# A change to a kernel

A Trainium2 kernel in raw Bass. Each change is traced through the code before it is run; then its result is given, and at the end why.

## The inputs

From the reference program:

~~~python
D_MODEL = 1024
BATCH = 1
SEQ = 256
DEPTH = 1
RET_HEADS = 4
RET_DK = 128
RET_DV = 256
RET_CHUNK = 128
ROPE_BASE = 10000.0
ATT_PATTERNS = ((128, 1), (512, 4), (2048, 16))
ATT_GROUPS = 3
ATT_HEADS_PER_GROUP = 4
ATT_HEADS = ATT_GROUPS * ATT_HEADS_PER_GROUP
ATT_DH = 128
ATT_QBLOCK = 128
REL_BUCKETS = 32
REL_MAX_EXACT = REL_BUCKETS // 2
REL_MAX_DIST = 2048
N_EXPERTS = 32
TOP_K = 4
D_EXPERT = D_MODEL
SWIGLU_LIMIT = 7.0
SWIGLU_ALPHA = 1.702
MOE_BLOCK = 128
EPS = 1e-6
GN_EPS = 1e-5
RET_QK_W = RET_HEADS * RET_DK
RET_V_W = RET_HEADS * RET_DV
ATT_W = ATT_HEADS * ATT_DH
ATT_OUT_W = ATT_HEADS_PER_GROUP * ATT_DH
IN_SPLITS = (RET_QK_W, RET_QK_W, RET_V_W, RET_V_W, ATT_W, ATT_W, ATT_W, D_MODEL, D_MODEL)
IN_W = 9728
DEPTH_2 = 2
N_MIXERS = 2
HEAD_DIM = 64
N_MIX_HEADS = 12
W_MIX = N_MIX_HEADS * HEAD_DIM
N_MEM_HEADS = 4
W_MEM = N_MEM_HEADS * HEAD_DIM
N_MEM = 256
GMLP_CHUNK = 128
MOBA_BLOCK = 256
MOBA_TOPK = 3
MOBA_Q_BLOCK = 64
LN_EPS = 1e-5
def setup_inputs(seed=0):
    out = dict(first_inputs(seed))
    for name, value in second_inputs(seed + 1).items():
        if name != "x":
            out[name + "_2"] = value
    return out
def setup_inputs(seed=0):
    import zlib
    import numpy as np
    out = dict(_drawn_inputs(seed))
    spreads = {}
    factors = {'g_mix': 4.208,
     'rel_bias': 5.609,
     'g_ffn': 3.565,
     'b_router': 5.51,
     'b_mlp1': 8.0,
     'b_mlp2': 45.157,
     'g_final': 2.715,
     'a_ln_v_g_2': 89.906,
     'a_ln_v_b_2': 91.574,
     'a_b_s_2': 8.948,
     'mem_2': 2.758,
     'w_mem_kv_2': 2.694}
    for name, (base, spread) in spreads.items():
        noise = np.random.default_rng([zlib.crc32(name.encode()), seed]).standard_normal(out[name].shape)
        drawn = base * np.exp(spread * noise) if base else spread * noise
        out[name] = __import__('jax').numpy.asarray(drawn.astype(out[name].dtype))
    for name, factor in factors.items():
        out[name] = (out[name] * factor).astype(out[name].dtype)
    return out
~~~

## The kernel

This version passes the check below. Parts that the changes do not touch are left out, as marked.

~~~python
import math
from contextlib import ExitStack
import numpy as np
import concourse.bass as bass
from concourse import mybir
FP32 = mybir.dt.float32
F32R = mybir.dt.float32r
I32 = mybir.dt.int32
ALU = mybir.AluOpType
ACT = mybir.ActivationFunctionType
AX = mybir.AxisListType
P = 128
S = 256
T = S // P
D = 1024
KC = D // P
N = 512
# ... lines 18 to 28 left out
HEADS, DH = 12, 64
# ... lines 30 to 34 left out
SLOT = 2048
RING = 12
BANKS = 8
WIDE = 256
UNIT = SLOT // 2
BUFFERS = 4
# ... lines 41 to 70 left out
    half = RDK // 2
# ... lines 72 to 90 left out
class Job:
    def __init__(self, name, by, slots, units):
        self.name, self.by, self.slots, self.units = name, by, slots, units
        self.index = self.bank = self.freed = self.before = self.hi = None
        self.apart = False
class Jobs:
    def __init__(self, banks):
        self.banks, self.turn = list(banks), 0
        self.list, self.by_name, self.counts, self.last_in = [], {}, {"act": 0, "dve": 0}, {}
        self.jobs = self.highs = self.parts = self.taken = 0
        self.slots, self.units, self.released, self.raw_released = [], [], {}, {}
        self.takes = {}
    def _slot(self, kind, src):
# ... lines 104 to 108 left out
        parts = 2 if kind == "wide" else -(-k * n // UNIT)
        new = list(range(len(self.units), len(self.units) + parts))
        for part in range(parts):
# ... lines 112 to 115 left out
    def rows(self, w, col, n=N):
        per = SLOT // n
# ... lines 118 to 121 left out
    def raw(self, src):
        return [self._slot("raw", src)]
    def add(self, name, by, slots=(), bank=None, high=False):
        job = Job(name, by, list(slots), [u for q in slots for u in self.slots[q][2]])
        job.index = self.jobs
        self.jobs += 1
        if bank is None:
            bank = self.banks[self.turn % len(self.banks)]
            self.turn += 1
        job.bank, job.before = bank, self.last_in.get(bank)
        self.last_in[bank] = job
        self.counts[by] += 1
        job.freed = self.counts[by]
        if high:
            self.highs += 1
            job.hi = self.highs
        self.list.append(job)
        self.by_name[name] = job
        self._release(job)
        return job
# ... lines 142 to 150 stand in the diff
        self.raw_released[slots[-1]] = ("taken", self.taken)
    def _release(self, job):
        for u in job.units[:-1]:
            if u not in self.released:
                self.parts += 1
                self.released[u] = ("part", self.parts)
        if job.units:
            self.released[job.units[-1]] = ("full", job.index + 1)
        for q in job.slots:
            if self.slots[q][0] == "raw":
                if q == job.slots[-1]:
                    self.raw_released[q] = ("full", job.index + 1)
# ... lines 163 to 165 left out
    def full(self, name):
        return self.by_name[name].index + 1
    def sequence(self):
        passed = 0
        head = [n for n, job in enumerate(self.list) if 0 in job.units][0]
        def split(u):
            yield "split", u
            for job in self.takes.get(u, ()):
                yield "take", job
        raw = [n for n, job in enumerate(self.list[:head]) if job.slots]
        start = raw[-1] if raw else head - 1
        for n, job in enumerate(self.list):
# ... lines 178 to 184 stand in the diff
                shared = len(job.units) - BUFFERS
                if job.name[-1] == "0":
                    before = job.units[:shared]
                else:
                    before, after = job.units[shared:-1], job.units[-1:]
            for part in (before, after):
                for u in part:
                    if u == passed:
                        passed += 1
                        if u + BUFFERS < len(self.units):
                            yield from split(u + BUFFERS)
                if part is before and job.index is not None:
                    yield "job", job
class Stream:
    def __init__(self, nc, sem, jobs, ring, ring_slots, high, low):
        self.nc, self.jobs, self.ring, self.ring_slots, self.high, self.low = nc, jobs, ring, ring_slots, high, low
        self.full, self.part, self.taken = sem("full"), sem("part_done"), sem("slot_taken")
        self.freed = {"act": sem("freed_by_act"), "dve": sem("freed_by_dve")}
        self.slot_here = [sem(f"slot_here{k}") for k in range(ring_slots)]
        self.hi_ready, self.lo_ready = sem("hi_ready"), sem("lo_ready")
    def wait_tensor(self, eng, release):
        which, n = release
        eng.wait_ge({"full": self.full, "part": self.part, "taken": self.taken}[which], n)
    def wait_freed(self, eng, name):
        job = self.jobs.by_name[name]
        eng.wait_ge(self.freed[job.by], job.freed)
    def wait_here(self, eng, q):
        eng.wait_ge(self.slot_here[q % self.ring_slots], 16 * (q // self.ring_slots + 1))
    def load(self, sp, q):
        kind, src, _ = self.jobs.slots[q]
        if q >= self.ring_slots:
            old = q - self.ring_slots
            if self.jobs.slots[old][0] == "raw":
                self.wait_tensor(sp, self.jobs.raw_released[old])
            else:
                sp.wait_ge(self.lo_ready, self.jobs.slots[old][2][-1] + 1)
        k, n = src.shape[1], src.shape[2]
        at = (q % self.ring_slots) * SLOT
        sp.dma_start(self.ring[:, at:at + k * n].rearrange("p (k n) -> p k n", n=n), src).then_inc(self.slot_here[q % self.ring_slots], 16)
    def views(self, u):
        q, part, chunks, n = self.jobs.units[u]
        at = (q % self.ring_slots) * SLOT
        if self.jobs.slots[q][0] == "wide":
            raw = self.ring[:, at:at + SLOT].rearrange("p (k n) -> p k n", k=KC)[:, :, P * part:P * part + P]
            return raw, *(b[:, u % BUFFERS, :].rearrange("p (k n) -> p k n", k=KC) for b in (self.high, self.low))
        raw = self.ring[:, at + UNIT * part:at + UNIT * part + chunks * n]
        return raw, self.high[:, u % BUFFERS, 0:chunks * n], self.low[:, u % BUFFERS, 0:chunks * n]
    def split_high(self, act, u):
        raw, hi, _ = self.views(u)
        self.wait_here(act, self.jobs.units[u][0])
        if u >= BUFFERS:
            self.wait_tensor(act, self.jobs.released[u - BUFFERS])
        self.nc.scalar.copy(hi, raw).then_inc(self.hi_ready, 1)
    def split_low(self, dve, u):
        raw, hi, lo = self.views(u)
        dve.wait_ge(self.hi_ready, u + 1)
        self.nc.vector.tensor_tensor(lo, raw, hi.bitcast(FP32), ALU.subtract).then_inc(self.lo_ready, 1)
    def start(self, pe, job):
        if job.before is not None:
            pe.wait_ge(self.freed[job.before.by], job.before.freed)
    def natural(self, pe, jobs, outs, xh, xl, ready=None):
        units = jobs[0].units
# ... lines 247 to 251 left out
        per = self.jobs.units[units[0]][2]
        for u, tiles, final in passes:
# ... lines 254 to 268 left out
            if final and u != units[-1]:
                last.then_inc(self.part, 1)
    def transposed(self, pe, job, bank, xh, xl):
        for a, u in enumerate(job.units):
# ... lines 273 to 279 left out
            last.then_inc(self.full if u == job.units[-1] else self.part, 1)
# ... lines 281 to 302 left out
def mixer(nc, M, A, scratch):
    x_sb, bank, small = M["x"], M["bank"], M["small"]
    ctx = ExitStack()
    RING_MIX = 4
    base = M["base"]
    arena = ctx.enter_context(nc.sbuf_tensor("mixer_arena", [P, 18944], FP32))
    M = dict(M, mixer=ctx.enter_context(nc.sbuf_tensor("mixer_consts", [P, TABLE_W["mixer"]], FP32)))
    ring = ctx.enter_context(nc.sbuf_tensor("mixer_ring", [P, RING_MIX * SLOT], FP32))
    high = ctx.enter_context(nc.sbuf_tensor("mixer_w_hi", [P, BUFFERS, UNIT], F32R))
    low = ctx.enter_context(nc.sbuf_tensor("mixer_w_lo", [P, BUFFERS, UNIT], F32R))
    xh = ctx.enter_context(nc.sbuf_tensor("mixer_x_hi", [P, 2 * KC, S], F32R))
    xl = ctx.enter_context(nc.sbuf_tensor("mixer_x_lo", [P, 2 * KC, S], F32R))
    rows_mod = free(base, 0, 4, D)
# ... lines 316 to 323 left out
    rv = free(arena, 4096, T, D)
    sig = free(arena, 4096, T, D)
    rg = free(arena, 6144, T, D)
    akT = free(arena, 8192, AG * AH, S)
    g_ffn_row = free(arena, 8192, D)
    nT = free(arena, 11264, KC, S)
    hT = free(arena, 0, KC, S)
    av = free(arena, 11264, T, AG * AH * ADH)
    probsT = free(arena, 14336, 2, 2 * AG, P)
    tab = arena[0:AH, 14336:14336 + AG * TAB].rearrange("p (g n) -> p g n", g=AG)
    sT = free(arena, 14336, 2, 2, P)
# ... lines 335 to 341 stand in the diff
    negmax, mx2, lsum, rsum = small[:, 80:82], free(small, 84, 2, 2), free(small, 88, 2, 2), small[:, 92:94]
    rows16, b12 = arena[0:4 * KC, 4096:4096 + P], M["b12"]
    columns = free(small, 96, 3 * KC)
    g_col, shift_b, scale_b = columns[:, 0:KC], columns[:, KC:2 * KC], columns[:, 2 * KC:3 * KC]
    shift, scale, scale_1 = (free(small, 120 + KC * n, KC) for n in range(3))
# ... lines 347 to 354 stand in the diff
            g, j = ada_left.pop(0)
            ada_piece(g, j)
            if j == 3:
                jobs.add(f"ada{g}", "dve", bank=BANKS - 1)
    jobs.add("cT", "act")
    for g in range(AG):
        jobs.add(f"tab{g}", "act")
    for t in range(T):
        for half in range(2):
# ... lines 364 to 372 stand in the diff
    for n in range(2):
        for t in range(T):
            jobs.add(f"rT{n}{t}", "act")
# ... lines 376 to 378 left out
    units = [(h, t) for h in range(RH) for t in range(T)]
# ... lines 380 to 383 left out
    for what, col in (("aq", 3072), ("ak", 4608)):
# ... lines 385 to 399 left out
    for u in range(len(units) + 1):
# ... lines 401 to 408 left out
        if filler:
            for _ in range(2 if u == 1 else 1):
                name, by, w, col = filler.pop(0)
                jobs.pair(name, by, jobs.rows(w, col))
# ... lines 413 to 426 stand in the diff
    for half in range(2):
        jobs.pair(f"wo{half}", "dve", jobs.rows(A["w_o"][0], N * half))
    with ctx:
        def sem(name):
            return ctx.enter_context(nc.semaphore("mix_" + name))
        stream = Stream(nc, sem, jobs, ring, RING_MIX, high, low)
        full, freed_by_act, freed_by_dve = stream.full, stream.freed["act"], stream.freed["dve"]
        wait_freed, xh_ready, ga_applied = stream.wait_freed, sem("xh_ready"), sem("ga_applied")
        const_here, table_here, x_here, tiny_here, rel_here = sem("const_here"), sem("table_here"), sem("x_here"), sem("tiny_here"), sem("rel_here")
        columns_ready, hx_high, hx_low, scale_ready, h_value = sem("columns_ready"), sem("hx_high"), sem("hx_low"), sem("scale_ready"), sem("h_value")
# ... lines 437 to 444 left out
        def high_places(job, b, parts=None):
            parts = xh if parts is None else parts
# ... lines 447 to 454 left out
        def _(sp):
            sp.dma_start(rows16[0:KC, :], A["c"][0].rearrange("(k p) -> k p", p=P)).then_inc(tiny_here, 16)
            sp.dma_start(rows16[KC:2 * KC, :], A["g_mix"][0].rearrange("(k p) -> k p", p=P)).then_inc(tiny_here, 16)
            sp.dma_start(rows16[2 * KC:4 * KC, :], A["b_ada"][0, 0:2 * D].rearrange("(k p) -> k p", p=P)).then_inc(tiny_here, 16)
            sp.dma_start(M["common"][:, :], A["table_common"]).then_inc(const_here, 16)
            sp.dma_start(x_sb[:, :, :], A["x"][0].rearrange("(t p) d -> p t d", p=P)).then_inc(x_here, 16)
            for q in range(len(jobs.slots)):
                stream.load(sp, q)
                if q == 8:
                    sp.dma_start(M["mixer"][:, :], A["table_mixer"]).then_inc(table_here, 16)
                    sp.dma_start(M["b12"][:, :], A["b_ada"][0].rearrange("(k n) -> k n", n=N)).then_inc(table_here, 16)
        @block.gpsimd
        def _(pool):
# ... lines 468 to 473 left out
            pool.wait_ge(hx_low, KC)
# ... lines 475 to 478 left out
            pool.dma_start(g_ffn_row.unsqueeze(1), A["g_ffn"][0:1, :].partition_broadcast(P)).then_inc(ffn_row_here, 16)
            pool.wait_ge(ffn_row_here, 16)
        @block.scalar
        def _(act):
# ... lines 483 to 488 left out
            for what, job in jobs.sequence():
                if what == "split":
                    stream.split_high(act, job)
# ... lines 492 to 496 left out
                if job.hi:
                    act.wait_ge(full, job.index + 1)
                    dst, src = high_places(job, b)
# ... lines 500 to 510 stand in the diff
                        nc.scalar.activation(M["var8"], M["var8"], ACT.Sqrt).then_inc(ret_root_ready, 1)
                    continue
                if name == "tab0":
# ... lines 514 to 517 left out
                if name == "cT":
                    nc.scalar.copy(columns, b[:, KC:4 * KC]).then_inc(columns_ready, 1)
                    last = nc.scalar.activation(cs, b[:, 0:KC], ACT.Silu)
                elif name.startswith("nT"):
                    t, half = int(name[2]), int(name[3])
                    last = nc.scalar.copy(nT[:, 4 * half:4 * half + 4, P * t:P * t + P], b.rearrange("p (k s) -> p k s", k=4))
# ... lines 524 to 532 stand in the diff
                elif name.startswith("rT"):
                    n, t = int(name[2]), int(name[3])
                    last = nc.scalar.copy(qkT[:, n, :, P * t:P * t + P], b.rearrange("p (h s) -> p h s", h=RH))
                elif name.startswith("rg"):
# ... lines 537 to 541 left out
                elif name.startswith("ak"):
                    n = int(name[2:])
                    last = nc.scalar.copy(akT[:, 2 * n:2 * n + 2, :], b.rearrange("p (a s) -> p a s", a=2))
# ... lines 545 to 555 left out
                elif name[:2] in ("sa", "sb"):
                    u = int(name[2:])
                    h, t = units[u]
                    w, part = P * (t + 1), "ab".index(name[1])
# ... lines 560 to 569 left out
        def _(dve):
            step = Chain(dve, dve_step)
            wait_freed(dve, "cT")
            dve.wait_ge(squares_ready, T)
            nc.vector.tensor_scalar(rstd, sumsq, 1.0 / D, EPS, ALU.mult, ALU.add).then_inc(mean_ready, 1)
# ... lines 575 to 577 left out
            for t in range(T):
                nc.vector.tensor_scalar(hnat[:, t, :], x_sb[:, t, :], rstd[:, t:t + 1], None, ALU.mult).then_inc(h_ready, 1)
            dve.wait_ge(columns_ready, 1)
            step.mark(nc.vector.tensor_scalar(scale_1, scale_b, 1.0, None, ALU.add))
            wait_freed(dve, "cT")
            cos, sin = const(M, "cos", T, 64), const(M, "sin", T, 64)
            decay = const(M, "decay", 2, RH, P)
            def divide(u):
# ... lines 586 to 590 left out
                nc.vector.tensor_scalar(pr, pr, rsum[:, u % 2:u % 2 + 1], None, ALU.mult).then_inc(probs_ready, 1)
            def take(job):
                g, j = int(job.name[3]), int(job.name[5])
                at = (job.slots[0] % RING_MIX) * SLOT
                stream.wait_here(dve, job.slots[0])
                for k in range(2):
                    rows, c = ring[:, at + D * k:at + D * k + D], cs[:, 2 * j + k:2 * j + k + 1]
                    if j + k == 0:
                        if g > 2:
                            dve.wait_ge(full, jobs.full(f"ada{g - 1}"))
                        step(nc.vector.tensor_scalar(ada_sums[g], rows, c, None, ALU.mult))
                        continue
                    if k == 0:
                        dve.wait_ge(stream.taken, job.freed - 1)
# ... lines 605 to 607 left out
                    else:
                        ins.then_inc(stream.taken, 1)
            for what, job in jobs.sequence():
# ... lines 611 to 618 left out
                if job.hi:
                    dve.wait_ge(full, job.index + 1)
                    dve.wait_ge(xh_ready, job.hi)
                    dst, src = high_places(job, b, xl)
                    nc.vector.tensor_tensor(dst, src, high_places(job, b)[0].bitcast(FP32), ALU.subtract).then_inc(freed_by_dve, 1)
# ... lines 624 to 626 left out
                if job.by != "dve":
                    if name[:2] == "ga":
                        half, t = int(name[2]), int(name[4])
                        cols = slice(N * half, N * half + N)
                        wait_freed(dve, f"ro{half}t{t}")
                        wait_freed(dve, name)
                        nc.vector.tensor_tensor(m1[:, t, cols], m1[:, t, cols], sig[:, t, cols], ALU.mult).then_inc(ga_applied, 1)
                    if name[:2] == "sb":
                        u = int(name[2:])
                        w = P * (units[u][1] + 1)
                        ba = bank[jobs.by_name[f"sa{u}"].bank].rearrange("p (g k) -> p g k", k=S)[:, :, 0:w]
                        dve.wait_ge(full, jobs.full(name))
                        step.mark(nc.vector.tensor_reduce(mx2[:, u % 2, 0:1], ba, AX.XY, ALU.max))
                        step(nc.vector.tensor_reduce(mx2[:, u % 2, 1:2], b[:, 0:w], AX.X, ALU.max))
                        nc.vector.tensor_reduce(negmax[:, u % 2:u % 2 + 1], mx2[:, u % 2, :], AX.X, ALU.max, negate=True).then_inc(max_ready, 1)
                        if u < 2:
                            divide(u)
# ... lines 644 to 652 stand in the diff
                    step.sync()
                    nc.vector.tensor_tensor(scale_1, b[:, 0:KC], scale_1, ALU.add).then_inc(freed_by_dve, 1)
# ... lines 655 to 681 stand in the diff
                    dve.wait_ge(full, job.index + 1)
                    if T * i + t:
                        dve.wait_ge(rot_ready, T * i + t)
                    else:
# ... lines 686 to 688 left out
                    c1 = cos[:, t, :].unsqueeze(1).to_broadcast([P, RH, 64])
                    s1 = sin[:, t, :].unsqueeze(1).to_broadcast([P, RH, 64])
                    lo, hi = rot[:, t, i, :, 0:64], rot[:, t, i, :, 64:128]
                    step.mark(nc.vector.tensor_tensor(lo, v[:, :, 0:64], c1, ALU.mult))
                    step.mark(nc.vector.tensor_tensor(hi, v[:, :, 0:64], s1, ALU.mult))
                    step.mark(nc.vector.tensor_tensor(rtmp[:, 0], v[:, :, 64:128], s1, ALU.mult))
                    nc.vector.tensor_tensor(rtmp[:, 1], v[:, :, 64:128], c1, ALU.mult).then_inc(freed_by_dve, 1)
                    step.sync()
                    dve.wait_ge(freed_by_dve, job.freed)
# ... lines 698 to 700 left out
                if name.startswith("rs"):
# ... lines 702 to 705 left out
                    nc.vector.tensor_tensor(sT[:, u % 2, 0:t + 1, :], src, decay[:, 0:t + 1, h, :], ALU.mult).then_inc(freed_by_dve, 1)
                    continue
                if name.startswith("ry"):
# ... lines 709 to 714 left out
                    nc.vector.tensor_copy(ynat[:, t, RDV * h:RDV * h + RDV], b[:, 0:RDV]).then_inc(freed_by_dve, 1)
                    if u == 7:
                        step.sync()
                        dve.wait_ge(freed_by_dve, job.freed)
# ... lines 719 to 722 left out
                        for v, (h, t) in enumerate(units):
                            y = ynat[:, t, RDV * h:RDV * h + RDV]
                            step.mark(nc.vector.tensor_scalar(y, y, M["mv8"][:, v, 0:1], M["var8"][:, v:v + 1], ALU.subtract, ALU.mult))
                        step.sync()
                        for t in range(T):
                            nc.vector.tensor_tensor(rg[:, t, :], rg[:, t, :], ynat[:, t, :], ALU.mult).then_inc(ret_ready, 1)
                    continue
                half, t = int(name[2]), int(name[4])
                cols = slice(N * half, N * half + N)
                dve.wait_ge(full, job.index + 1)
                if name.startswith("to"):
                    wait_freed(dve, f"gb{half}t{t}")
                    nc.vector.tensor_tensor(sig[:, t, cols], sig[:, t, cols], b, ALU.mult).then_inc(freed_by_dve, 1)
                    dve.wait_ge(freed_by_dve, job.freed)
# ... lines 737 to 743 stand in the diff
                    nc.vector.tensor_tensor(x_sb[:, t, cols], x_sb[:, t, cols], sig[:, t, cols], ALU.add).then_inc(x_ready, 1)
            dve.wait_ge(x_ready, 2 * T)
        @block.tensor
        def _(pe):
            ones, anti = const(M, "ones"), const(M, "anti")
            pe.wait_ge(const_here, 16)
            pe.wait_ge(tiny_here, 48)
            def bias_of(b, n, width):
                pick = ident[0:12, n:n + 1].to_broadcast([12, width])
                return nc.tensor.matmul(b, pick, b12[:, :], start=False, stop=True)
# ... lines 754 to 759 stand in the diff
                    continue
                stream.start(pe, job)
                if name == "cT":
                    last = nc.tensor.transpose(b[:, 0:4 * KC], rows16[:, :], ident[0:4 * KC, 0:4 * KC])
                elif name.startswith("tab"):
                    g = int(name[3:])
                    if g == 0:
                        pe.wait_ge(rel_ready, 1)
                        pe.wait_ge(rel_here, 32)
# ... lines 769 to 791 stand in the diff
                        pe.wait_ge(h_ready, t + 1)
                    else:
                        pe.wait_ge(merged_ready, 2 * T)
                    src = hnat if name[0] == "n" else m1
                    for k in range(4):
                        last = nc.tensor.transpose(b[:, P * k:P * k + P], src[:, t, N * half + P * k:N * half + P * k + P], ident)
                elif name.startswith("rT"):
                    i, t = int(name[2]), int(name[3])
                    pe.wait_ge(rot_ready, T * i + t + 1)
                    for h in range(RH):
                        last = nc.tensor.transpose(b[:, P * h:P * h + P], rot[:, t, i, h, :], ident)
# ... lines 803 to 851 left out
                else:
# ... lines 853 to 856 left out
                    if name == "rqt0":
                        ready = lambda n: pe.wait_ge(hx_low, 2 * n + 2)
# ... lines 859 to 867 left out
def experts(nc, M, A):
    x_sb, psum, bank, small = M["x"], M["psum"], M["bank"], M["small"]
    ctx = ExitStack()
    ring = ctx.enter_context(nc.sbuf_tensor("expert_ring", [P, RING * SLOT], FP32))
    arena = ctx.enter_context(nc.sbuf_tensor("expert_arena", [P, 10752], FP32))
# ... lines 873 to 894 left out
    rows_mod = free(M["base"], 0, 4, D)
    sumsq, rstd = small[:, 0:2], small[:, 2:4]
    top, gate4, first = free(small, 8, T, 8), free(small, 24, T, 4), free(small, 32, T, 8)
# ... lines 898 to 900 left out
    ident, ones, before = const(M, "ident"), const(M, "ones"), const(M, "before")
# ... lines 902 to 907 left out
    jobs = Jobs(range(BANKS))
    for t in range(T):
        for half in range(2):
# ... lines 911 to 916 left out
    with ctx:
        def sem(name):
            return ctx.enter_context(nc.semaphore("moe_" + name))
        full, freed_by_act, freed_by_dve = sem("full"), sem("freed_by_act"), sem("freed_by_dve")
# ... lines 921 to 933 left out
        def wait_freed(eng, name):
            job = jobs.by_name[name]
            eng.wait_ge(freed[job.by], job.freed)
# ... lines 937 to 944 left out
        def _(sp):
            def up_load(i, e, k, free_first):
# ... lines 947 to 949 left out
                sp.dma_start(ring[:, WIDE_SLOT * k:WIDE_SLOT * (k + 1)], src).then_inc(up_here[k], 16)
            def down_load(i, e, k, free_first):
# ... lines 952 to 954 left out
                sp.dma_start(ring[:, WIDE_SLOT * (UP + k):WIDE_SLOT * (UP + k + 1)], src).then_inc(down_here[k], 16)
# ... lines 956 to 958 left out
            for h in range(2):
                for part in range(2):
                    r = CAP * h + E * part
                    sp.dma_start(bias_raw[r:r + E, 0:D], A["b_mlp1"][0, :, D * h:D * h + D]).then_inc(bias_here, 16)
                    sp.dma_start(bias_raw[r:r + E, D:D + N], A["b_mlp2"][0, :, N * h:N * h + N]).then_inc(bias_here, 16)
# ... lines 964 to 981 left out
        def _(act):
# ... lines 983 to 986 left out
            for t in range(T):
                act.wait_ge(full, jobs.full(f"hT{t}1"))
                nc.scalar.copy(actT[:, 4:8, P * t:P * t + P], bank[jobs.by_name[f"hT{t}1"].bank].rearrange("p (k s) -> p k s", k=4)).then_inc(freed_by_act, 1)
# ... lines 990 to 993 left out
            nc.scalar.copy(bias[:, :], bias_raw).then_inc(high_ready, 1)
            def gather_out(pairs, part):
                act.wait_ge(gathered, pairs * 2 + part + 1)
                nc.scalar.copy(xg[:, 4 * part:4 * part + 4], bank[BG].rearrange("p (k j s) -> p k j s", k=4, j=2)).then_inc(xg_ready, 1)
# ... lines 998 to 1000 left out
            def y_out(i):
                act.wait_ge(down_used, (i + 1) * DOWN)
                nc.scalar.copy(y_sb, bank[BY]).then_inc(y_ready, 1)
            def aT_out(i):
                act.wait_ge(aT_full, i + 1)
                nc.scalar.copy(aT, bank[BA].rearrange("p (k s) -> p k s", k=4)).then_inc(aT_ready, 1)
# ... lines 1007 to 1030 left out
        def _(dve):
# ... lines 1032 to 1034 left out
            nc.vector.tensor_scalar(rstd, sumsq, 1.0 / D, EPS, ALU.mult, ALU.add).then_inc(mean_ready, 1)
            dve.wait_ge(root_ready, 1)
            step(nc.vector.reciprocal(rstd, rstd))
            for t in range(T):
                step(nc.vector.scalar_tensor_tensor(hn[:, t, :], x_sb[:, t, :], rstd[:, t:t + 1], rows_mod[:, 2, :], ALU.mult, ALU.mult))
                nc.vector.tensor_tensor(hn[:, t, :], hn[:, t, :], rows_mod[:, 1, :], ALU.add).then_inc(h_ready, 1)
            for t in range(T):
                dve.wait_ge(full, jobs.full(f"hT{t}0"))
                nc.vector.tensor_copy(actT[:, 0:4, P * t:P * t + P], bank[jobs.by_name[f"hT{t}0"].bank].rearrange("p (k s) -> p k s", k=4)).then_inc(freed_by_dve, 1)
            dve.wait_ge(row_here, 48)
            for t in range(T):
                dve.wait_ge(full, jobs.full(f"lg{t}"))
                nc.vector.tensor_tensor(logits[:, t, :], bank[jobs.by_name[f"lg{t}"].bank][:, 0:E], br, ALU.add).then_inc(freed_by_dve, 1)
# ... lines 1048 to 1135 left out
            def start(name):
                job = jobs.by_name[name]
                if job.before is not None:
                    pe.wait_ge(freed[job.before.by], job.before.freed)
                return bank[job.bank]
# ... lines 1141 to 1261 left out
def layer(nc, M, A, i, out=None):
    x_sb, bank, small = M["x"], M["bank"], M["small"]
    ctx = ExitStack()
    RING_LAYER = 4
    QK = W_MIX // P
    CAT, HID, MEM = KC, KC, 2 * KC
    arena = ctx.enter_context(nc.sbuf_tensor(f"layer{i}_arena", [P, 9728], FP32))
    ring = ctx.enter_context(nc.sbuf_tensor(f"layer{i}_ring", [P, RING_LAYER * SLOT], FP32))
    high = ctx.enter_context(nc.sbuf_tensor(f"layer{i}_w_hi", [P, BUFFERS, UNIT], F32R))
    low = ctx.enter_context(nc.sbuf_tensor(f"layer{i}_w_lo", [P, BUFFERS, UNIT], F32R))
    xh = ctx.enter_context(nc.sbuf_tensor(f"layer{i}_x_hi", [P, HID + FC2, S], F32R))
    xl = ctx.enter_context(nc.sbuf_tensor(f"layer{i}_x_lo", [P, HID + FC2, S], F32R))
# ... lines 1274 to 1288 left out
    ident, upto, causal = const(M, "ident"), const(M, "upto"), const(M, "causal")
    jobs = Jobs(range(BANKS))
    w_kv, w_in = A["w_mem_kv_2"], A["b_w_in_2" if i else "a_w_in_2"][0]
    units = [("mem", 0, t) for t in range(T)]
    if i:
        units += [("self", c, t) for c in range(3) for t in range(T)]
    def scores(u):
        by = "act" if units[u][0] == "mem" else "dve"
# ... lines 1297 to 1307 left out
        jobs.banks = list(range(BANKS // 2, BANKS))
# ... lines 1309 to 1312 left out
        jobs.banks, jobs.turn = list(range(BANKS)), 0
# ... lines 1314 to 1333 left out
    else:
# ... lines 1335 to 1337 left out
        def some():
            if fill:
                name, col = fill.pop(0)
# ... lines 1341 to 1356 left out
    for half in range(2):
# ... lines 1358 to 1363 left out
    for half in range(2):
        jobs.pair(f"fo{half}", "dve", jobs.rows(A["w_ffn_out_2"][i], N * half), apart=half == 1)
    with ctx:
        def sem(name):
            return ctx.enter_context(nc.semaphore(f"layer{i}_{name}"))
        stream = Stream(nc, sem, jobs, ring, RING_LAYER, high, low)
        full, freed_by_act, freed_by_dve, wait_freed = stream.full, stream.freed["act"], stream.freed["dve"], stream.wait_freed
# ... lines 1371 to 1416 left out
        def _(act):
# ... lines 1418 to 1428 left out
            for what, job in jobs.sequence():
# ... lines 1430 to 1436 left out
                if job.hi:
                    act.wait_ge(full, job.index + 1)
                    dst, src = two_parts(job, b, xh)
# ... lines 1440 to 1446 left out
                if name[:2] in ("sa", "sb"):
                    u, part = int(name[2:]), "ab".index(name[1])
# ... lines 1449 to 1451 left out
                    for n in range(2):
                        at = 2 * part + n
                        dst = probs[:, u % 2, at, 0:w]
# ... lines 1455 to 1468 left out
                if name[:2] in ("vn", "un"):
                    n, t = int(name[2]), int(name[4])
                    w = W_MIX - N if n else N
                    dst = v_nat if name[0] == "v" else u_nat
# ... lines 1473 to 1498 left out
        def _(dve):
            step = Chain(dve, step_sem)
            roots = [0]
            def take_sums():
                for t in range(T):
                    for half in range(2):
                        cols = slice(N * half, N * half + N)
# ... lines 1506 to 1539 left out
            for what, job in jobs.sequence():
# ... lines 1541 to 1551 left out
                if job.hi:
                    dve.wait_ge(full, job.index + 1)
                    dve.wait_ge(xh_ready, job.hi)
                    dst, src = two_parts(job, b, xl)
# ... lines 1556 to 1564 left out
                if name[:2] in ("sa", "sb"):
                    u, part = int(name[2:]), "ab".index(name[1])
# ... lines 1567 to 1592 left out
                elif name.startswith("sv"):
# ... lines 1594 to 1596 left out
                    for j in range(4):
                        g = 4 * n + j
                        cols = u_nat[:, :, DH * g:DH * g + DH]
                        last = nc.vector.scalar_tensor_tensor(cols, b.rearrange("p (g c d) -> p g c d", g=4, c=T)[:, j], bsT[:, g:g + 1], cols, ALU.add, ALU.mult)
                    last.then_inc(freed_by_dve, 1)
                elif name[:2] in ("pr", "fo"):
                    half, t = int(name[2]), int(name[4])
                    cols = x_sb[:, t, N * half:N * half + N]
# ... lines 1605 to 1622 left out
        def _(pe):
# ... lines 1624 to 1627 left out
            for job in jobs.list:
# ... lines 1629 to 1672 left out
                elif name[:2] in ("sa", "sb"):
                    u, part = int(name[2:]), "ab".index(name[1])
# ... lines 1675 to 1729 left out
def program(nc, A, out):
    scratch = nc.dram_tensor("bias_by_distance", (AG * AH, TAB), FP32, kind="Internal").ap()
    with ExitStack() as ctx:
        def sb(name, shape, dt=FP32):
            return ctx.enter_context(nc.sbuf_tensor(name, shape, dt))
        psum = ctx.enter_context(nc.psum_tensor("psum", [P, BANKS * N], FP32))
        M = {
# ... lines 1737 to 1742 left out
            "b12": sb("b12", [12, N]),
# ... lines 1744 to 1759 left out
    arrays, A = {}, {}
# ... lines 1761 to 1764 left out
        A[name] = nc.dram_tensor(f"in_{name}_dram", a.shape, _mybir.dt.from_np(a.dtype), kind="ExternalInput").ap()
# ... lines 1766 to 1769 left out
~~~

## The check

Each version is built for the chip and then run in the instruction-level simulator with its race detector on. The run must end, and the outputs must be finite and agree with the reference within bounds. A version can fail by a data race, a semaphore race, a deadlock, NaN or inf, wrong values, a read of memory that it has not written, or a refusal by the build. The simulator fills memory that was never written with NaN and refuses most reads of bytes that still belong to an earlier tile.

## Change 1, to the kernel above

~~~diff
--- before.py
+++ after.py
@@ -142,9 +142,13 @@
     def pair(self, name, by, slots, apart=False):
         for t in range(T):
             self.add(f"{name}t{t}", by, slots).apart = apart
-    def piece(self, name, slots):
-        job = Job(name, None, list(slots), [])
+    def piece(self, name, by, slots):
+        job = Job(name, by, list(slots), [])
         self.list.append(job)
+        if by == "pe":
+            self.parts += 1
+            self.raw_released[slots[-1]] = ("part", self.parts)
+            return
         self.takes.setdefault(len(self.units) - 1, []).append(job)
         self.taken += 1
         job.freed = self.taken
@@ -178,7 +182,10 @@
             if n == start + 1:
                 for job_taken in self.takes.get(-1, ()):
                     yield "take", job_taken
-                for u in range(min(BUFFERS, len(self.units))):
+                for u in range(2):
+                    yield from split(u)
+            if n == head:
+                for u in range(2, BUFFERS):
                     yield from split(u)
             before, after = job.units, []
             if job.apart:
@@ -335,7 +342,7 @@
     rtmp = free(arena, 14848, 2, RH, 64)
     hankel = free(arena, 15872, AG, AH, S)
     ada_sums = [free(arena, 8192, D), free(arena, 9216, D)] + [free(base, 3072, D)] * 4
-    mod4 = ctx.enter_context(nc.sbuf_tensor("mixer_mod", [P, 2, N], FP32))[:, :, :]
+    mod4 = ctx.enter_context(nc.sbuf_tensor("mixer_mod", [P, 4, D // 4], FP32))[:, :, :]
     sumsq, rstd = small[:, 0:2], small[:, 2:4]
     cs, bias_rel = small[:, 8:16], small[0:BUCKETS + 1, 16:28]
     stats, mv = free(small, 32, RH, 6), free(small, 64, RH, 2)
@@ -347,8 +354,11 @@
     ident = const(M, "ident")
     jobs = Jobs(range(BANKS - 1))
     w_in = A["w_in"][0]
-    def ada_piece(g, j):
-        jobs.piece(f"ada{g}.{j}", jobs.raw(A["w_ada"][0, 2 * P * j:2 * P * (j + 1), D * g:D * (g + 1)].rearrange("(k p) n -> p k n", p=P)))
+    ada_last = {}
+    def ada_piece(g, j, by="dve"):
+        if by == "dve":
+            ada_last[g] = jobs.taken + 1
+        jobs.piece(f"ada{g}.{j}", by, jobs.raw(A["w_ada"][0, 2 * P * j:2 * P * (j + 1), D * g:D * (g + 1)].rearrange("(k p) n -> p k n", p=P)))
     ada_left = [(g, j) for g in range(2, 6) for j in range(4)]
     def some_ada():
         if ada_left:
@@ -364,9 +374,13 @@
             jobs.add(f"nT{t}{half}", "act")
     for g in (1, 0):
         for j in range(4):
-            ada_piece(g, j)
-    for g in (1, 0):
-        jobs.add(f"col{g}", "dve")
+            ada_piece(g, j, "pe" if j == 1 + g else "dve")
+    for name in ("col1", "col0a", "col0b"):
+        jobs.add(name, "dve")
+    def column(g, k):
+        job = jobs.by_name["col1" if g else "col0a" if k < 4 else "col0b"]
+        n = k if g else k % 4
+        return job, bank[job.bank][:, n:n + 1]
     for name, col in (("rq", 0), ("rk", 512), ("rv0", 1024), ("rv1", 1536)):
         jobs.pair(name, "dve" if name in ("rq", "rk") else "act", jobs.rows(w_in, col))
         some_ada()
@@ -413,14 +427,14 @@
             if u == 1:
                 jobs.add("ao0", "dve", high=True)
         elif u == len(units) - 1:
-            for n in range(4, 8):
-                jobs.add(f"mod{n}", "act")
+            for n in range(8):
+                jobs.add(f"mod{2 + n // 4}.{n % 4}", "act")
         some_ada()
     assert not filler and not ada_left
     for half in range(2):
         jobs.pair(f"to{half}", "dve", jobs.rows(A["w_att_o"][0], N * half))
-    for n in range(8, 12):
-        jobs.add(f"mod{n}", "dve" if n in (8, 9) else "act")
+    for n in range(8):
+        jobs.add(f"mod{4 + n // 4}.{n % 4}", "act" if n // 4 else "dve")
     for t in range(T):
         for half in range(2):
             jobs.add(f"mT{t}{half}", "dve", high=True)
@@ -500,11 +514,11 @@
                     nc.scalar.copy(dst, src).then_inc(xh_ready, 1)
                     continue
                 if job.by != "act":
-                    if name == "col0":
+                    if name in ("col0a", "col0b"):
                         act.wait_ge(freed_by_act, jobs.by_name["nT11"].freed)
                         act.wait_ge(scale_ready, 1)
-                        wait_freed(act, "col0")
-                        for k in range(KC):
+                        wait_freed(act, name)
+                        for k in range(4) if name == "col0a" else range(4, KC):
                             nc.scalar.activation(xh[:, k, :], nT[:, k, :], ACT.Identity, bias=shift[:, k:k + 1], scale=scale[:, k:k + 1]).then_inc(hx_high, 1)
                     if name == "ry7":
                         act.wait_ge(var_ready, 1)
@@ -524,9 +538,8 @@
                 elif name.startswith("tab"):
                     last = nc.scalar.copy(tab[:, int(name[3:]), :], b[0:AH, 0:TAB])
                 elif name.startswith("mod"):
-                    n = int(name[3:])
-                    dst = rows_mod[:, {4: 0, 6: 1, 10: 3}[n - n % 2], N * (n % 2):N * (n % 2) + N]
-                    last = nc.scalar.copy(dst, b)
+                    g, i = int(name[3]), int(name[5])
+                    last = nc.scalar.copy(rows_mod[:, {2: 0, 3: 1, 5: 3}[g], D // 4 * i:D // 4 * (i + 1)], b[:, 0:D // 4])
                 elif name.startswith("rv"):
                     n, t = int(name[2]), int(name[4])
                     last = nc.scalar.copy(rv[:, t, N * n:N * n + N], b)
@@ -644,9 +657,7 @@
                     continue
                 if name.startswith("ada"):
                     dve.wait_ge(full, job.index + 1)
-                    g = int(name[3:])
-                    r = slice(2 * 32 * (g % 2), 2 * 32 * (g % 2) + 2 * 32)
-                    nc.vector.tensor_copy(mod4[r, g // 2 - 1, :], b[r, :]).then_inc(freed_by_dve, 1)
+                    nc.vector.tensor_copy(mod4[:, int(name[3:]) - 2, :], b[:, 0:D // 4]).then_inc(freed_by_dve, 1)
                     continue
                 if name == "col1":
                     dve.wait_ge(full, job.index + 1)
@@ -655,27 +666,27 @@
                     dve.wait_ge(freed_by_dve, job.freed)
                     nc.vector.tensor_tensor(scale, scale_1, g_col, ALU.mult).then_inc(scale_ready, 1)
                     continue
-                if name == "col0":
+                if name in ("col0a", "col0b"):
                     dve.wait_ge(full, job.index + 1)
-                    nc.vector.tensor_tensor(shift, b[:, 0:KC], shift_b, ALU.add).then_inc(freed_by_dve, 1)
+                    part = range(4) if name == "col0a" else range(4, KC)
+                    nc.vector.tensor_tensor(shift[:, part[0]:part[0] + 4], b[:, 0:4], shift_b[:, part[0]:part[0] + 4], ALU.add).then_inc(freed_by_dve, 1)
                     dve.wait_ge(scale_ready, 1)
                     dve.wait_ge(freed_by_dve, job.freed)
                     wait_freed(dve, "nT11")
-                    for k in range(KC + 1):
-                        if k < KC:
+                    for k in [*part, None]:
+                        if k is not None:
                             nc.vector.tensor_scalar(hT[:, k, :], nT[:, k, :], scale[:, k:k + 1], shift[:, k:k + 1], ALU.mult, ALU.add).then_inc(h_value, 1)
-                        if k:
-                            dve.wait_ge(h_value, k)
-                            dve.wait_ge(hx_high, k)
-                            nc.vector.tensor_tensor(xl[:, k - 1, :], hT[:, k - 1, :], xh[:, k - 1, :].bitcast(FP32), ALU.subtract).then_inc(hx_low, 1)
+                        low = part[-1] if k is None else k - 1
+                        if low >= part[0]:
+                            dve.wait_ge(h_value, low + 1)
+                            dve.wait_ge(hx_high, low + 1)
+                            nc.vector.tensor_tensor(xl[:, low, :], hT[:, low, :], xh[:, low, :].bitcast(FP32), ALU.subtract).then_inc(hx_low, 1)
                     continue
                 if name.startswith("mod"):
-                    n = int(name[3:])
+                    cols = slice(D // 4 * int(name[5]), D // 4 * (int(name[5]) + 1))
                     dve.wait_ge(full, job.index + 1)
-                    half = N * (n % 2)
                     dve.wait_ge(ffn_row_here, 16)
-                    dst, row = rows_mod[:, 2, :], g_ffn_row
-                    nc.vector.scalar_tensor_tensor(dst[:, half:half + N], b, 1.0, row[:, half:half + N], ALU.add, ALU.mult).then_inc(freed_by_dve, 1)
+                    nc.vector.scalar_tensor_tensor(rows_mod[:, 2, cols], b[:, 0:D // 4], 1.0, g_ffn_row[:, cols], ALU.add, ALU.mult).then_inc(freed_by_dve, 1)
                     continue
                 if name[:2] in ("rq", "rk"):
                     i, t = "qk".index(name[1]), int(name[3])
@@ -737,7 +748,7 @@
                     dve.wait_ge(ga_applied, 2 * T)
                     nc.vector.tensor_tensor(m1[:, t, cols], m1[:, t, cols], sig[:, t, cols], ALU.add).then_inc(merged_ready, 1)
                 elif name.startswith("wo"):
-                    wait_freed(dve, "mod5")
+                    wait_freed(dve, "mod2.3")
                     dve.wait_ge(merged_ready, 2 * T)
                     nc.vector.tensor_tensor(sig[:, t, cols], b, rows_mod[:, 0, cols], ALU.mult).then_inc(freed_by_dve, 1)
                     dve.wait_ge(freed_by_dve, job.freed)
@@ -754,6 +765,19 @@
             for job in jobs.list:
                 name = job.name
                 if job.index is None:
+                    if job.by == "pe":
+                        g, j = int(name[3]), int(name[5])
+                        stream.wait_here(pe, job.slots[0])
+                        at = (job.slots[0] % RING_MIX) * SLOT
+                        wait_freed(pe, "cT")
+                        for k in range(KC):
+                            col, out = column(g, k)
+                            first = k in ((0,) if g else (0, 4))
+                            if first:
+                                stream.start(pe, col)
+                            for a in range(2):
+                                last = nc.tensor.matmul(out, ring[:, at + D * a + P * k:at + D * a + P * k + P], cs[:, 2 * j + a:2 * j + a + 1], start=first and a == 0, stop=False)
+                        last.then_inc(stream.part, 1)
                     continue
                 b = bank[job.bank]
                 if len(job.units) and name[-2:] == "t1":
@@ -769,23 +793,26 @@
                     last = nc.tensor.matmul(b[0:AH, 0:TAB], bias_rel[:, AH * g:AH * g + AH], onehot[:, g, :], start=True, stop=True)
                 elif name.startswith("ada"):
                     g = int(name[3:])
-                    pe.wait_ge(stream.taken, 4 * (g + 1))
+                    pe.wait_ge(stream.taken, ada_last[g])
                     if g == 2:
                         pe.wait_ge(table_here, 32)
-                    for n in range(2):
-                        r = 32 * (2 * (g % 2) + n)
-                        nc.tensor.matmul(b[r:r + 32, :], ones[:, 0:32], ada_sums[g][:, N * n:N * n + N], start=True, stop=False)
-                        last = bias_of(b[r:r + 32, :], 2 * g + n, 32)
+                    for i in range(4):
+                        out = b[32 * i:32 * i + 32, 0:D // 4]
+                        nc.tensor.matmul(out, ones[:, 0:32], ada_sums[g][:, D // 4 * i:D // 4 * (i + 1)], start=True, stop=False)
+                    for i in range(4):
+                        out = b[32 * i:32 * i + 32, 0:D // 4]
+                        row = 2 * g + i // 2
+                        last = nc.tensor.matmul(out, ident[0:12, row:row + 1].to_broadcast([12, 32]), b12[:, D // 4 * (i % 2):D // 4 * (i % 2 + 1)], start=False, stop=True)
                 elif name.startswith("mod"):
-                    n = int(name[3:])
-                    wait_freed(pe, f"ada{n // 2}")
-                    r = 32 * (n % 4)
-                    last = nc.tensor.matmul(b, ones[r:r + 1, :], mod4[r:r + 1, n // 8, :], start=True, stop=True)
+                    g, i = int(name[3]), int(name[5])
+                    wait_freed(pe, f"ada{g}")
+                    r = 32 * i
+                    last = nc.tensor.matmul(b[:, 0:D // 4], ones[r:r + 1, :], mod4[r:r + 1, g - 2, :], start=True, stop=True)
                 elif name.startswith("col"):
                     g = int(name[3])
-                    pe.wait_ge(stream.taken, 4 * (2 - g))
-                    for k in range(KC):
-                        last = nc.tensor.matmul(b[:, k:k + 1], ada_sums[g][:, P * k:P * k + P], ones[:, 0:1], start=True, stop=True)
+                    pe.wait_ge(stream.taken, ada_last[g])
+                    for k in {"col1": range(KC), "col0a": range(4), "col0b": range(4, KC)}[name]:
+                        last = nc.tensor.matmul(column(g, k)[1], ada_sums[g][:, P * k:P * k + P], ones[:, 0:1], start=False, stop=k == KC - 1 or (g == 0 and k == 3))
                 elif name.startswith("nT") or name.startswith("mT"):
                     t, half = int(name[2]), int(name[3])
                     if name[0] == "n":
~~~

### Trace

1. The diff in order.
   - `piece` gains `by`. A "pe" piece is released by `("part", self.parts)` and skips `takes`/`taken`.
   - `sequence` splits units 0 and 1 at `start + 1`, and units 2 and 3 at `head`.
   - `mod4` goes from [P,2,512] to [P,4,256], the same bytes.
   - `ada_last` holds the `taken` target per group.
   - Pieces ada1.2 and ada0.1 go to PE. `col0` becomes `col0a`/`col0b`, and `column` maps (g,k) to a PSUM column.
   - The four mod jobs per pair of groups become eight, 256 columns wide.
   - ACT and DVE handlers for `col0a`, `col0b`, `mod` and `ada` follow, and "wo" waits on `mod2.3`.
   - PE gains a piece branch; its ada, mod and col branches are rewritten.

2. Counters. Piece order is ada1.0 to ada1.3 (slots 0-3), then ada0.0 to ada0.3 (slots 4-7). DVE pieces get `freed` 1, 2, 3 (ada1.0, .1, .3) and 4, 5, 6 (ada0.0, .2, .3). PE pieces get part 1 (slot 2) and part 2 (slot 5). Do other parts come earlier? No unit exists before rq, so natural's part increments start at 3, and PE walks `jobs.list` in the order that assigned the numbers. `ada_last` is 3 for g=1, 6 for g=0 and 10 for g=2, since `jobs.taken + 1` is overwritten until j=3. The counts agree.

3. DVE's take. `j + k == 0` initialises the sum; both PE pieces have j of 1 or 2, so j=0 stays on DVE. `dve.wait_ge(stream.taken, job.freed - 1)`: ada1.3 waits for 2, which ada1.1 supplies; ada0.2 waits for 4, which ada0.0 supplies. No wait skips a number.

4. Does the ring deadlock? Slot 4 waits taken 1, slot 5 taken 2, slot 6 part 1, slot 7 taken 3, slot 8 taken 4, slot 9 part 2.
   - PE reaches ada1.2 after cT, the tabs and nT. `h_ready` is raised by DVE before its job loop, so nT does not depend on takes.
   - ada1.2 needs slot 2, cT freed and col1's bank. ada0.1 needs slot 5. Neither depends on a column job having run.
   - DVE then takes six pieces, and split 0 and 1 need only slot 8.
   - Units 2 and 3 sit in slot 9 and are split at head, after col0b in both ACT and DVE.
   - ada2.0 is keyed on unit 3 and its slot 10 waits taken 5.
   Every chain ends. For a list with no raw jobs before head, `start + 1 == head`, so 0, 1, 2, 3 still come in order.

5. PSUM ownership of the columns. The pool has seven rotating banks: cT 0, tabs 1-3, nT 4, 5, 6, 0, col1 1, col0a 2, col0b 3. Could PE write early onto a live bank? `stream.start(pe, col)` runs at the first k of each column job and waits for the bank's previous job, a tab freed by ACT. No job is listed between the pieces and the columns, so nothing else owns those banks. The second `stream.start` at the column job repeats a wait already met.

6. Accumulation. ada1.2: k=0, a=0 has `start=True`; k=0, a=1 adds; k=1, a=0 has `start=False` on a cleared column. By the Trainium skill's PSUM page, the start clears the bits of the whole bank on the quadrants written, and a matmul without it overwrites where the bit is clear and adds where it is set. Each output is [128,1], all four quadrants. So columns 1 to 7 overwrite once, add once, then `ones` adds the DVE sum with `start=False`. For g=0, starts come at k=0 and k=4, in two different banks with n = k % 4. One start per bank, so no column loses its partial.

7. Operands of the piece: `ring[:, at + D*a + P*k ...]` is row 256j+128a+p, output column 128k+m; `cs[:, 2j+a]` is the matching input chunk. DVE multiplies the same chunk in `take` through `2 * j + k`. Both are FP32. `cs` is ordered by `wait_freed(pe, "cT")`, since its Silu carries the increment. The release increment sits on the last matmul, and that page says matmuls complete in program order, so SP cannot refill a slot still being read.

8. col0a and col0b. DVE writes shift[0:4], then [4:8]; ACT waits `wait_freed(act, name)` before reading its half. DVE's second write and ACT's first-half reads touch different bytes. The loop for col0a: k=0 gives low=-1, skipped; k=1 gives low 0; None gives low 3. For col0b: k=4 gives low 3, below part[0]=4, skipped; None gives low 7. Waits `h_value` and `hx_high` of low+1 match cumulative counts, and `hx_low` still ends at 8. `low` becomes local to the DVE function; its printed lines read the name only inside this loop, while `stream` received the buffer earlier.

9. The ada jobs in bank 7. For i=0..3 the output is partitions 32i..32i+31, columns 0..255. Start clears only its own quadrant, so quadrant 3's start leaves quadrants 0 to 2 intact, and all biases follow. Bias row `2g + i//2`, columns 256(i%2), equals flat offset 1024g+256i. For g=5, i=3 the row is 11, the last of b12's twelve. DVE copies all 128 partitions, all written.

10. The mod jobs read `mod4[32i, g-2, :]` with `ones[32i]`, a K=1 product starting at 0, 32, 64 or 96. Columns land at 256i. Groups map 2→0, 3→1, 5→3 on ACT and 4→2 on DVE. `wait_freed(pe, f"ada{g}")` covers mod4. Is rows_mod[3], which shares bytes with ada_sums[5], overwritten too soon? mod5 follows ada5's freeing, and that follows its matmuls. "wo" waiting on mod2.3 covers all four quarters, since ACT's freed count is ordered.

11. Eight mod jobs over seven banks: the eighth waits for the first, freed by an ACT copy needing only its own `full`. The later DVE group waits on `ffn_row_here`, which pool raises after `hx_low` 8. The shifted rotation affects later jobs only through `job.bank` and `before`, both computed. Some attention branches are left out; the printed ones look banks up by name.

12. Weighing: the riskiest new access is PE accumulating into the column banks before their jobs are issued. It is closed by `stream.start(pe, col)` together with `start=first and a == 0`. The slot handoff is closed by `last.then_inc(stream.part, 1)`. No step followed a fault to the end; what remains is unseen lines that might name an old job. The forecast is a pass.

Verdict before the run: it passes the check (chance of passing: 86 in 100).

### Result

The version passed the check. It also gave the right result on a Trainium2 chip.

## Why change 1 passed

A near version failed with a data race:

~~~text
PsumBankConflict: PSUM bank conflict (core 0): PE WRITE(psum) and the earlier PE WRITE(psum) both use PSUM bank 5, partitions 0-31, and nothing orders them: the earlier instruction is PE instruction #1561 and engine PE is only synchronized with PE instructions through #1551. PSUM collision: two Tensor Engine matmuls from different row tiles (stationary operands at SBUF partitions 0 and 32, tiling mode 32x128) write the same PSUM bank quadrant (partitions 0-127 and 0-127) without ordering. The PE array runs different row tiles of one tiling mode concurrently; on trn2 this is NRT error 1004 (PSUM_COLLISION) at 4 or more fp32 columns per matmul and silently wrong sums at 1-2 columns.
[cut]
~~~

From that version to this one (the hunks that bear on the fault; 3 others are left out):

~~~diff
--- before.py
+++ after.py
@@ -428,12 +428,12 @@
                 jobs.add("ao0", "dve", high=True)
         elif u == len(units) - 1:
-            for n in range(4, 8):
-                jobs.add(f"mod{n}", "act")
+            for n in range(8):
+                jobs.add(f"mod{2 + n // 4}.{n % 4}", "act")
         some_ada()
     assert not filler and not ada_left
     for half in range(2):
         jobs.pair(f"to{half}", "dve", jobs.rows(A["w_att_o"][0], N * half))
-    for n in range(8, 12):
-        jobs.add(f"mod{n}", "dve" if n in (8, 9) else "act")
+    for n in range(8):
+        jobs.add(f"mod{4 + n // 4}.{n % 4}", "act" if n // 4 else "dve")
     for t in range(T):
         for half in range(2):
@@ -808,9 +805,8 @@
                         last = nc.tensor.matmul(out, ident[0:12, row:row + 1].to_broadcast([12, 32]), b12[:, D // 4 * (i % 2):D // 4 * (i % 2 + 1)], start=False, stop=True)
                 elif name.startswith("mod"):
-                    n = int(name[3:])
-                    wait_freed(pe, f"ada{n // 2}")
-                    for i in range(2):
-                        r = 32 * (2 * (n % 2) + i)
-                        last = nc.tensor.matmul(b[:, D // 4 * i:D // 4 * (i + 1)], ones[r:r + 1, :], mod4[r:r + 1, n // 2 - 2, :], start=True, stop=True)
+                    g, i = int(name[3]), int(name[5])
+                    wait_freed(pe, f"ada{g}")
+                    r = 32 * i
+                    last = nc.tensor.matmul(b[:, 0:D // 4], ones[r:r + 1, :], mod4[r:r + 1, g - 2, :], start=True, stop=True)
                 elif name.startswith("col"):
                     g = int(name[3])
~~~

The place closest to breaking is the PE branch for `mod`. Its K=1 matmuls read `mod4[r:r + 1, g - 2, :]` at partitions 0, 32, 64 or 96, so they are different row tiles. The change keeps one row tile in a bank at a time: each job `mod{g}.{i}` issues a single matmul, `r = 32 * i`, into its own `b[:, 0:D // 4]`. Successive jobs take successive banks of seven. The eighth of a run returns to the first one's bank, and `stream.start(pe, job)` waits there until that bank is freed.

The near version looped `for i in range(2)` with `r = 32 * (2 * (n % 2) + i)` and put both products into one `b`, at columns 0 to 255 and 256 to 511. The message reports row tiles 0 and 32 in bank 5 with nothing ordering them; the lines give exactly that pair for even `n`. Disjoint columns do not help. The rule is in the message and in the Trainium skill's PSUM page: different row tiles may not write one bank quadrant at the same time. The kernel before the change also had one matmul per `mod` job.

In the `ada` job, bank 7 receives different column tiles, and every bias matmul starts at row 0, so the bias matmuls share one row tile. The near version on a chip: not run.

The trace in hindsight. The forecast was right. The deciding fact, one row tile per bank, was never tested: step 10 noted the starts "0, 32, 64 or 96" without asking which bank they share, and step 12 named the column banks as the riskiest access instead. Step 11 holds the closing wait, the eighth `mod` job waiting for the first over seven banks, but uses it only against deadlock. Steps 4 to 7 soundly close the piece handoff and the early column accumulation. Step 11 admits left-out attention branches and step 12 unseen lines that might name an old job; the passing run settles those for the simulator, and the chip gave the right result too.

To carry over. When a change splits K=1 or small-K matmuls over partitions 0, 32, 64 and 96, list the row tile and PSUM bank of each, and check that two row tiles of one tiling mode reaching one bank quadrant have a wait or an explicit drain between them, even when their columns are disjoint.
